# A change to a kernel

A Trainium2 kernel in raw Bass for eight cores. Each change is traced through the code before it is run; then its result is given, and at the end why.

## The inputs

From the reference program:

~~~python
D_MODEL = 1024
BATCH = 2
SEQ = 8192
DEPTH = 1
HEAD_DIM = 64
GRID_W = 64
NA_HEADS = 8
NA_KH_MAX = 8
NA_KW = 16
NA_QCB = NA_KW
NA_SPAN = 2 * NA_KW
SW_HEADS = 8
SW_KV_HEADS = 2
SW_WINDOW = 128
SW_BLOCK = 128
T5_BUCKETS = 32
T5_MAX_DIST = 128
FFN_HIDDEN = -(-8 * D_MODEL // (3 * 256)) * 256
A_W = NA_HEADS * HEAD_DIM
B_QW = SW_HEADS * HEAD_DIM
B_KVW = SW_KV_HEADS * HEAD_DIM
IN_WIDTHS = [A_W, A_W, A_W, B_QW, B_KVW, B_KVW, D_MODEL, D_MODEL]
IN_WIDTH = sum(IN_WIDTHS)
IN_SPLITS = list(np.cumsum(IN_WIDTHS)[:-1])
RMS_EPS = 1e-6
NEG_INF = -1e30
def setup_inputs(seed: int = 0) -> dict:
    key = jax.random.key(seed)
    ks = jax.random.split(key, 18)
    f32 = jnp.float32
    def w(k, shape, fan_in):
        return jax.random.normal(k, shape, f32) * fan_in ** -0.5
    def gain(k, shape):
        return 1.0 + 0.05 * jax.random.normal(k, shape, f32)
    return {
        "x": jax.random.normal(ks[0], (BATCH, SEQ, D_MODEL), f32),
        "norm_mix": gain(ks[1], (DEPTH, D_MODEL)),
        "w_in": w(ks[2], (DEPTH, D_MODEL, IN_WIDTH), D_MODEL),
        "q_norm_a": gain(ks[3], (DEPTH, HEAD_DIM)),
        "k_norm_a": gain(ks[4], (DEPTH, HEAD_DIM)),
        "rpb_a": 0.1 * jax.random.normal(ks[5], (DEPTH, 2 * NA_KH_MAX - 1, 2 * NA_KW - 1, NA_HEADS), f32),
        "q_norm_b": gain(ks[6], (DEPTH, HEAD_DIM)),
        "k_norm_b": gain(ks[7], (DEPTH, HEAD_DIM)),
        "sink_b": 1.0 + 0.5 * jax.random.normal(ks[8], (DEPTH, SW_HEADS), f32),
        "t5_table": 0.1 * jax.random.normal(ks[9], (T5_BUCKETS, SW_HEADS), f32),
        "w_branch_a": w(ks[10], (DEPTH, A_W, D_MODEL), A_W),
        "w_branch_b": w(ks[11], (DEPTH, B_QW, D_MODEL), B_QW),
        "w_out": w(ks[12], (DEPTH, D_MODEL, D_MODEL), D_MODEL),
        "norm_ffn": gain(ks[13], (DEPTH, D_MODEL)),
        "w_gate": w(ks[14], (DEPTH, D_MODEL, FFN_HIDDEN), D_MODEL),
        "w_up": w(ks[15], (DEPTH, D_MODEL, FFN_HIDDEN), D_MODEL),
        "w_down": w(ks[16], (DEPTH, FFN_HIDDEN, D_MODEL), FFN_HIDDEN),
    }
~~~

## The kernel

This version passes the check below. Parts that the changes do not touch are left out, as marked.

~~~python
import numpy as np
import concourse.bass as bass
import concourse.mybir as mybir
from concourse.bass_utils import run_bass_kernel_spmd
F32 = mybir.dt.float32
BF16 = mybir.dt.bfloat16
AF = mybir.ActivationFunctionType
ALU = mybir.AluOpType
AX = mybir.AxisListType
NCORES = 8
D = 1024
T = 8192
TOK = 2048
NT = 16
NE = 20
FF = 2816
NFC = 22
NEG = -30000.0
EPS = 1e-6
HS = 4 * 20 * 16
MYBASE = 17920
SB_TOP = 229376
TOTAL = SB_TOP - MYBASE
_TILE_ORDER = np.arange(128).reshape(2, 8, 8).transpose(1, 0, 2).reshape(128)
def _t5_bucket(rel):
    half = 16
    max_exact = 8
    ret = (rel > 0).astype(np.int32) * half
    n = np.abs(rel)
    large = max_exact + (np.log(np.maximum(n, 1) / max_exact)
                         / np.log(128 / max_exact) * (half - max_exact)).astype(np.int32)
    large = np.minimum(large, half - 1)
    return ret + np.where(n < max_exact, n, large)
# ... lines 34 to 57 left out
def _build_tabB(t5):
    out = np.full((3, 128, 8, 128), NEG, dtype=np.float32)
    k = _TILE_ORDER[:, None]
    q = _TILE_ORDER[None, :]
    for jb in range(3):
        rel = (jb - 1) * 128 + k - q
        ok = np.abs(rel) <= 128
        vals = t5[_t5_bucket(rel), :]
        vals = np.where(ok[:, :, None], vals, np.float32(NEG))
        out[jb] = np.transpose(vals, (0, 2, 1))
    return np.ascontiguousarray(np.transpose(out, (1, 0, 2, 3)).reshape(128, 3 * 1024))
def build_program():
    nc = bass.Bass("TRN2", target_bir_lowering=False)
    PE, DVE, ACT, POOL, SP = nc.tensor, nc.vector, nc.scalar, nc.gpsimd, nc.sync
    def din(name, shape, dt=F32):
        return nc.dram_tensor(name, list(shape), dt, kind="ExternalInput").ap()
# ... lines 74 to 86 left out
    out = nc.dram_tensor("out", [TOK, D], F32, kind="ExternalOutput").ap()
    gts = nc.dram_tensor("gts", [4, 8, 128, 1024], BF16).ap()
    vscr = nc.dram_tensor("vscr", [10, 8, 2, 16, 520], BF16).ap()
    def at(name, shape, dt, rel):
        nbytes = int(np.prod(shape[1:])) * (4 if dt == F32 else 2)
        assert rel % 32 == 0, (name, rel)
        assert rel + nbytes <= TOTAL, (name, rel, nbytes, TOTAL)
        return nc.alloc_sbuf_tensor_at(name, list(shape), dt, offset=MYBASE + rel)
    QAT = at("QAT", [128, NT, 4, 128], BF16, 0)
    QBT = at("QBT", [128, NT, 4, 128], BF16, 16384)
    hT = at("hT", [128, 8, TOK], BF16, 32768)
    KBT = at("KBT", [128, 18 * 128], BF16, 65536)
    VB = at("VB", [128, 18, 2, 65], BF16, 70144)
    tabBsb = at("tabBsb", [128, 3, 1024], BF16, 74848)
    ZA = 80992
    tabAsb = at("tabAsb", [128, 6 * HS], BF16, ZA)
    KAT = at("KAT", [128, 4, NE * 128], BF16, ZA + 15360)
    Z1 = ZA + 35840
    CB = TOTAL - 5216
    gvec = at("gvec", [128, D], F32, CB)
    ident = at("ident", [128, 128], BF16, CB + 4096)
    SM = CB + 4096 + 256
# ... lines 109 to 128 left out
    NV = 5
    vst = [at("vst%d" % i, [128, 8, 65], BF16, Z1 + (51200 + 1056 * i if i < 3 else 33792 + 1056 * (i - 3)))
           for i in range(NV)]
    ZQ = Z1 + 54368
    Wsb["qA"] = at("WqA", [128, 8, 512], BF16, ZQ)
    Wsb["qB"] = at("WqB", [128, 8, 512], BF16, ZQ + 8192)
    ZS = ZQ + 16384
# ... lines 136 to 138 left out
    TAIL = ZS + 16384
# ... lines 140 to 143 left out
    VA = [at("VA%d" % i, [128, 10, 520], BF16, Z1 + 10400 * i) for i in range(2)]
    PT = [at("PT%d" % i, [128, 4, 320], BF16, Z1 + 20800 + 2560 * i) for i in range(6)]
    PR = [at("PR%d" % i, [128, 768], BF16, Z1 + 36160 + 1536 * i) for i in range(3)]
    ot = [at("ot%d" % i, [128, 256], BF16, Z1 + 40768 + 512 * i) for i in range(2)]
    ZG = Z1 + 42080
# ... lines 149 to 153 left out
    WY = [at("WY%d" % i, [128, 8, 128], BF16, wy_at[i]) for i in range(8)]
    ZB = ZA
# ... lines 156 to 158 left out
    ZO = ZB + 18432
    Wout = at("Wout", [128, 8, D], BF16, ZO)
    ZX = ZO + 16384
    xt2 = [at("xt2_%d" % i, [128, D], F32, ZX + 4096 * i) for i in range(4)]
    ZL = ZX + 16384
    gl = [at("gl%d" % i, [128, 1024], BF16, ZL + 2048 * i) for i in range(6)]
    ZF = ZL + 12288
# ... lines 166 to 173 left out
    WGU = [at("WGU%d" % j, [128, 2, 8, 128], BF16, gu_at[j]) for j in range(NFC)]
# ... lines 175 to 181 left out
    WD = [at("WD%d" % j, [128, D], BF16, d_at[j]) for j in range(NFC)]
    ps = nc.alloc_psum_tensor("ps", [128, 4096], F32)
    def bank(k, n=1):
        return ps[:, 512 * k:512 * (k + n)]
    def bankbf(k, n=1):
        return ps[:, 512 * k:512 * (k + n)].bitcast(BF16)
    def sem(name):
        return nc.alloc_semaphore(name)
# ... lines 190 to 195 left out
    s_stat, s_var, s_rsx, s_hs = sem("stat"), sem("var"), sem("rsx"), sem("hs")
    s_xtr, s_hT = sem("xtr"), sem("hT")
    s_vmm, s_vev, s_vone, s_scale = sem("vmm"), sem("vev"), sem("vone"), sem("scale")
    s_vst = [sem("vst%d" % i) for i in range(NV)]
    s_proj, s_vb, s_sq, s_red = sem("proj"), sem("vb"), sem("sq"), sem("red")
    s_rstd, s_qn, s_ttr, s_turn = sem("rstd"), sem("qn"), sem("ttr"), sem("turn")
    s_tab, s_zero = sem("tab"), sem("zero")
    s_qT = [sem("qT%d" % i) for i in range(4)]
# ... lines 204 to 206 left out
    s_wg = [sem("wg%d" % i) for i in range(4)]
    s_gmm, s_tanh, s_sig = sem("gmm"), sem("tanh"), sem("sig")
    s_gst = [sem("gst%d" % i) for i in range(3)]
    s_sB, s_expB, s_mulB, s_pvB = sem("sB"), sem("expB"), sem("mulB"), sem("pvB")
# ... lines 211 to 218 left out
    s_h2, s_h2tr, s_h2T = sem("h2"), sem("h2tr"), sem("h2T")
    s_wgu = [sem("wgu%d" % j) for j in range(11)]
    s_wd = [sem("wd%d" % j) for j in range(6)]
    s_gu, s_silu, s_u, s_dmm, s_fin = sem("gu"), sem("silu"), sem("u"), sem("dmm"), sem("fin")
    s_x2l = [sem("x2l%d" % i) for i in range(2)]
    s_ost = [sem("ost%d" % i) for i in range(2)]
    SPAN = [0, 8, 24, 32]
    CBS = (0, 3, 1, 2)
    VAR = [0, 1, 1, 2]
    NA, NB, NGATE = 80, 48, 64
    unitsA = [(hh, cb, kt) for cb in CBS for hh in range(2) for kt in range(10)]
    KAv = KAT[:].rearrange("p a (k b x c) -> p a k b x c", b=8, x=2, c=16)
    NXP = 7
    VONES = (0, 1, 5, 6, 18, 19)
    def hT_of(e):
        if 2 <= e <= 17:
            return hT, (e - 2) * 128
        return hTh, (e if e < 2 else e - 16) * 128
    def width(m):
        return 1024 if m >= NE else 640 if 1 <= m <= 18 else 512
    def proj_bank(m):
        return (2, 0, 6, 4)[(m - NE) % 4] if m >= NE else 4 if m == 19 else 2 * (m % 2)
    def quads(kt):
        return max(kt - 2, 0), min(kt, 7)
    def pv_unit(j):
        return 10 * (j // 4) + 3 + 2 * (j % 4)
    PV_AT = {n: [j for j in range(32) if pv_unit(j) + 2 == n] for n in range(NA + NB)}
    OT_AT = {n: [j for j in range(32) if pv_unit(j) + 4 == n] for n in range(NA + NB)}
    GMM_AT = {n: range(24 + 3 * n, 27 + 3 * n) for n in range(NA)}
    GMM_AT.update({NA + n: range(264 + 248 * n // NB, 264 + 248 * (n + 1) // NB) for n in range(NB)})
    GATE_AT = {n: [m // 8 for m in GMM_AT[n] if m % 8 == 7] for n in range(NA + NB)}
    LEAD = 5
    FRONT = {e: e + LEAD for e in range(10)}
    FRONT.update({11: 15, 13: 16, 15: 17, 17: 18, 19: 19})
    def gate_bank(g):
        return 2 + g if g < 2 else 6 + g % 2
    NG = 8
    STEPS = [("Y", 0, c) for c in range(8)] + [("Y", 1, 0), ("Y", 1, 1)]
    for x in range(22):
        STEPS += [("X", x // 2, x % 2), ("Y", (10 + x) // 8, (10 + x) % 8)]
    STEPS += [("X", 11, 0), ("X", 11, 1)]
    for j in range(NG):
        STEPS += [("G", 0, j), ("X", 12 + j // 2, j % 2)]
    X2_AT = {STEPS.index(("X", t, 1)) + 6: t + 4 for t in range(NT - 4)}
    H2_AT = {STEPS.index(("X", t, 1)) + 2: t for t in range(NT)}
    TR_AT = {STEPS.index(("X", t, 1)) + 5: t for t in range(NT)}
    AFTER = {u: ([(0, j) for j in range(NG, NFC)] if u == 0 else [(u, j) for j in range(NFC)]) for u in range(4)}
    def pe_program():
        def x_turn(e):
            if e == 0:
                PE.wait_ge(s_ident, 1)
            PE.wait_ge(s_hs, e + 1)
            if e > 0:
                PE.wait_ge(s_hT, e)
            pT = bankbf(4)
            for c in range(8):
                ins = PE.transpose(out=pT[:, c * 128:(c + 1) * 128], in_=hb[e % 4][:, c * 128:(c + 1) * 128],
                                   identity=ident[:])
            ins.then_inc(s_xtr, 1)
        def project(e, group, pb):
            src, c0 = hT_of(e)
            for c in range(8):
                if e == 0 and group == "vA" and c == 4:
                    PE.wait_ge(s_vA2, 16)
                ins = PE.matmul(pb, lhsT=src[:, c, c0:c0 + 128], rhs=Wsb[group][:, c, :], start=(c == 0), stop=(c == 7))
            return ins
        def v_group(e):
            PE.wait_ge(s_hT, e + 1)
            if e == 0:
                PE.wait_ge(s_w["vA"], 16)
            if e >= 2:
                PE.wait_ge(s_vev, e - 1)
            project(e, "vA", bank(6 + e % 2)).then_inc(s_vmm, 1)
        def k_group(e):
            bk = proj_bank(e)
            if e == 0:
                PE.wait_ge(s_w["kA"], 16)
            if e == 19:
                PE.wait_ge(s_hT, NE)
            elif e >= 2:
                PE.wait_ge(s_qn, e - 1)
            ins = project(e, "kA", bank(bk))
            if width(e) == 640:
                if e == 1:
                    PE.wait_ge(s_w["kvB"], 16)
                ins = project(e, "kvB", bank(bk + 1)[:, 0:256])
            ins.then_inc(s_proj, 1)
        def turn(m):
            pT = bankbf(5)
            PE.wait_ge(s_qn, m + 1)
            if m > 0:
                PE.wait_ge(s_turn, m)
            for c in range(width(m) // 128):
                ins = PE.transpose(out=pT[:, c * 128:(c + 1) * 128], in_=qn[m % 3][:, c * 128:(c + 1) * 128],
                                   identity=ident[:])
            ins.then_inc(s_ttr, 1)
        def q_group(tt):
            bk = proj_bank(NE + tt)
            if tt == 0:
                PE.wait_ge(s_hT, NE)
                PE.wait_ge(s_qn, 18)
                PE.wait_ge(s_w["qA"], 32)
            elif tt == 1:
                PE.wait_ge(s_qn, 19)
            elif tt == 2:
                PE.wait_ge(s_vev, NE)
            elif tt == 3:
                PE.wait_ge(s_qn, 20)
                PE.wait_ge(s_turn, 20)
            else:
                PE.wait_ge(s_qn, NE + tt - 3)
            project(tt + 2, "qA", bank(bk))
            if tt == 0:
                PE.wait_ge(s_w["qB"], 32)
            project(tt + 2, "qB", bank(bk + 1)).then_inc(s_proj, 1)
        def scores_A(n):
            hh, cb, kt = unitsA[n]
            q0, q1 = quads(kt)
            nq = 64 * (q1 - q0 + 1)
            b0 = 2 * (n % 2)
            if n == 0:
                PE.wait_ge(s_qn, 34)
            elif n == 1:
                PE.wait_ge(s_tanh, 2)
            else:
                PE.wait_ge(s_expA, n - 1)
            if n < 8:
# ... lines 346 to 350 left out
                    hp = 64 * par
                    k0 = kt * 256 + 4 * SPAN[cb]
                    ins = PE.matmul(bank(b0 + par)[:, pl * nq:(pl + 1) * nq],
                                    lhsT=KAT[hp:hp + 64, p, k0:k0 + 128],
                                    rhs=QAT[hp:hp + 64, 2 * q0:2 * q1 + 2, p, 32 * cb:32 * cb + 32],
                                    start=True, stop=True)
            ins.then_inc(s_sA, 1)
        def values_A(j):
            n = pv_unit(j)
            hh, cb, kt = unitsA[n]
            m, base, bk = j % 4, n - kt, 4 + j % 2
            if j < 2:
                PE.wait_ge(s_qn, 36)
                PE.wait_ge(s_zero, 1)
            else:
                PE.wait_ge(s_oA, j - 1)
            if j % 8 == 0:
                PE.wait_ge(s_va[(j // 8) % 2], 16 * (j // 16 + 1))
            for a, k in enumerate([2 * m + 1, 2 * m + 2, 2 * m, 2 * m + 3]):
                if k != 2 * m:
                    PE.wait_ge(s_mulA, base + k + 1)
                un = base + k
                c0 = {2 * m: 192, 2 * m + 1: 128, 2 * m + 2: 64, 2 * m + 3: 0}[k]
                for h in range(4):
                    hd = 4 * hh + 2 * (h % 2) + h // 2
                    ins = PE.matmul(bank(bk)[:, 65 * (hd % 4):65 * (hd % 4) + 65],
                                    lhsT=PT[un % 6][:, h, c0:c0 + 128],
                                    rhs=VA[(j // 8) % 2][:, k, hd * 65:hd * 65 + 65],
                                    start=(a == 0 and h == 0), stop=(a == 3 and h == 3))
            ins.then_inc(s_pvA, 1)
        def turn_A(j):
            pT = bankbf(4 + j % 2)[:, 528:784]
            PE.wait_ge(s_nA, j + 1)
            for c in range(2):
                ins = PE.transpose(out=pT[:, c * 128:(c + 1) * 128], in_=ot[j % 2][:, c * 128:(c + 1) * 128],
                                   identity=ident[:])
            ins.then_inc(s_otA, 1)
        def gate_product(m):
            g, c = m // 8, m % 8
            q, u = g // 4, g % 4
            if c == 0:
                if u == 0:
                    PE.wait_ge(s_wg[q % 4], 16 * (q // 4 + 1))
                if g < 4:
                    PE.wait_ge(s_qn, 35 if g >= 2 else 33)
                else:
                    PE.wait_ge(s_tanh, g - 1)
            ins = PE.matmul(bank(gate_bank(g)), lhsT=wgr[q % 4][:, c, :], rhs=hT[:, c, u * 512:(u + 1) * 512],
                            start=(c == 0), stop=(c == 7))
            if c == 7:
                ins.then_inc(s_gmm, 1)
        def gate(g):
            for m in range(8 * g, 8 * g + 8):
                gate_product(m)
        def scores_B(n):
            t, j = n // 3, n % 3
            b0 = 2 * (n % 2)
            if n < 2:
                PE.wait_ge(s_expA, 79 + n)
            else:
                PE.wait_ge(s_expB, n - 1)
            for g in range(2):
                ins = PE.matmul(bank(b0 + g), lhsT=KBT[g * 64:(g + 1) * 64, (t + j) * 128:(t + j + 1) * 128],
                                rhs=QBT[g * 64:(g + 1) * 64, t], start=True, stop=True)
            ins.then_inc(s_sB, 1)
        def values_B(t):
            if t == 0:
                PE.wait_ge(s_oA, 32)
                PE.wait_ge(s_vb, 18)
                PE.wait_ge(s_scale, 4)
            else:
                PE.wait_ge(s_oB, t)
            for j in range(3):
                n = 3 * t + j
                PE.wait_ge(s_mulB, n + 1)
                for h in range(8):
                    g = h // 4
                    ins = PE.matmul(bank(4 + g)[:, 65 * (h % 4):65 * (h % 4) + 65],
                                    lhsT=PTb[n % 6][:, h * 128:(h + 1) * 128], rhs=VB[:, t + j, g, :],
                                    start=(j == 0 and h % 4 == 0), stop=(j == 2 and h % 4 == 3))
            ins.then_inc(s_pvB, 1)
        def turn_B(t):
            PE.wait_ge(s_nB, t + 1)
            for r in range(4):
                pT = bankbf(4 + r // 2)[:, 528 + (r % 2) * 128:528 + (r % 2) * 128 + 128]
                ins = PE.transpose(out=pT, in_=otb[t % 2][:, r * 128:(r + 1) * 128], identity=ident[:])
            ins.then_inc(s_otB, 1)
        def branch(u, c):
# ... lines 439 to 441 left out
            if u == 0:
                PE.wait_ge(s_xwy[c], 32 if c < NXP else 16)
            if k < 2:
                PE.wait_ge(s_expB, 47)
            else:
                PE.wait_ge(s_t1, k - 1)
            for p in range(4):
# ... lines 449 to 451 left out
            if k < 2:
                PE.wait_ge(s_expB, 48)
            else:
                PE.wait_ge(s_t2, k - 1)
            for p in range(4):
# ... lines 457 to 459 left out
        def output(t, half):
            u, i = t // 4, t % 4
            if i == 0 and half == 0:
                PE.wait_ge(s_yadd, 8 * u + 8)
                if u == 0:
                    PE.wait_ge(s_wout, 16)
            x = 2 * t + half
            if x < 2:
                PE.wait_ge(s_tanh, 63 + x)
            else:
                PE.wait_ge(s_res, x - 1)
            for k in range(8):
# ... lines 472 to 474 left out
        def h2_turn(t):
            PE.wait_ge(s_h2, t + 1)
            if t < 2:
                PE.wait_ge(s_oB, 16)
            else:
                PE.wait_ge(s_h2T, t - 1)
            pT = bankbf(4 + t % 2)
            for c in range(8):
                ins = PE.transpose(out=pT[:, c * 128:(c + 1) * 128], in_=h2b[t % 2][:, c * 128:(c + 1) * 128],
                                   identity=ident[:])
            ins.then_inc(s_h2tr, 1)
        def gate_up(u, j):
            s, k = j % 2, NFC * u + j
            if k == 0:
                PE.wait_ge(s_t1, 32)
            elif k == 1:
                PE.wait_ge(s_t2, 32)
            else:
                PE.wait_ge(s_u, k - 1)
            if u == 0 and j % 2 == 0:
                PE.wait_ge(s_wgu[j // 2], 32)
            if j == 0:
# ... lines 497 to 510 left out
        x_turn(1)
        for e in range(1, LEAD):
            if e > 1:
                x_turn(e + 1)
            v_group(e)
            if e == 1:
                x_turn(2)
        for e in range(NE):
            if e in FRONT:
                if FRONT[e] + 1 < NE:
                    x_turn(FRONT[e] + 1)
                v_group(FRONT[e])
            if e >= 2:
                turn(e - 2)
            k_group(e)
        for tt in range(NT):
            q_group(tt)
            if tt < 2:
                turn(NE - 2 + tt)
        for g in range(3):
            gate(g)
        for n in range(NA):
            scores_A(n)
            for m in GMM_AT[n]:
                gate_product(m)
            for j in OT_AT[n]:
                turn_A(j)
            for j in PV_AT[n]:
                values_A(j)
        for n in range(NB):
            scores_B(n)
# ... lines 542 to 545 left out
            for j in PV_AT[NA + n]:
                values_A(j)
            if n % 3 == 0 and n >= 6:
                turn_B(n // 3 - 2)
            if n % 3 == 1 and n >= 4:
                values_B(n // 3 - 1)
        turn_B(14)
        for i, (kind, a, b) in enumerate(STEPS):
            if i in TR_AT:
                h2_turn(TR_AT[i])
            if kind == "Y":
                branch(a, b)
            elif kind == "X":
                output(a, b)
            else:
                gate_up(a, b)
            if i == 0:
# ... lines 563 to 565 left out
        for u in range(4):
            for _, j in AFTER[u]:
                gate_up(u, j)
                if u == 0 and j == NG + 2:
                    h2_turn(14)
                    h2_turn(15)
            for i in range(4):
                tile = 4 * u + i
                d0 = 4 + 2 * (i % 2)
                if tile == 0:
                    PE.wait_ge(s_h2T, 16)
                elif tile == 1:
                    PE.wait_ge(s_res, 32)
                else:
                    PE.wait_ge(s_fin, tile - 1)
                for c in range(2):
                    for j in range(NFC):
                        if i == 0 and c == 0:
                            PE.wait_ge(s_u, NFC * u + j + 1)
                        if tile == 0 and c == 0 and j % 4 == 0:
                            PE.wait_ge(s_wd[j // 4], 16 * min(4, NFC - j))
                        ins = PE.matmul(bank(d0 + c), lhsT=uT[j][:, i * 128:(i + 1) * 128],
                                        rhs=WD[j][:, c * 512:(c + 1) * 512], start=(j == 0), stop=(j == NFC - 1))
                ins.then_inc(s_dmm, 1)
    def dve_program():
        def h_scale(e):
            DVE.wait_ge(s_rsx, e + 1)
            if e == 0:
                DVE.wait_ge(s_scale, 2)
            DVE.scalar_tensor_tensor(out=hb[e % 4][:], in0=xt[e % 8][:], scalar=rsx[:, e:e + 1], in1=gvec[:],
                                     op0=ALU.mult, op1=ALU.mult).then_inc(s_hs, 1)
        def h_copy(e):
            dst, c0 = hT_of(e)
            DVE.wait_ge(s_xtr, e + 1)
            DVE.tensor_copy(out=dst[:, :, c0:c0 + 128],
                            in_=bankbf(4).rearrange("p (a t) -> p a t", a=8)).then_inc(s_hT, 1)
        def reduce(m):
            nh = width(m) // 64
            DVE.wait_ge(s_sq, m + 1)
            if m >= 3:
                DVE.wait_ge(s_rstd, m - 2)
            DVE.tensor_reduce(out=ssq[m % 3][:, 0:nh], in_=sq[m % 2][:, 0:nh, :], axis=AX.X,
                              op=ALU.add).then_inc(s_red, 1)
        def normalize(m):
            w, nh, s = width(m), width(m) // 64, m % 3
            DVE.wait_ge(s_rstd, m + 1)
            if width(m) == 640:
                DVE.wait_ge(s_vb, m)
# ... lines 614 to 619 left out
            DVE.tensor_tensor(
                out=(qq[m % 4] if m >= NE else qn[s])[:, 0:w].rearrange("p (h d) -> p h d", d=64),
                in0=bank(proj_bank(m), 2)[:, 0:w].rearrange("p (h d) -> p h d", d=64),
                in1=rstd[s][:, 0:nh].unsqueeze(2).to_broadcast([128, nh, 64]), op=ALU.mult).then_inc(s_qn, 1)
        def weigh_A(n):
            hh, cb, kt = unitsA[n]
# ... lines 626 to 636 left out
            if kt == 2:
                parts = [(12 * 16, 0, 64, 0), (64, 64, 128, 64)]
            elif kt == 7:
                parts = [(0, 0, 128, 0), (16 * 16, 128, 64, 128)]
            for t0, c0, w, s0 in parts:
# ... lines 642 to 644 left out
        def divide_A(j):
            i = j % 2
            ov = bank(4 + i)[:, 0:260].rearrange("p (h d) -> p h d", d=65)
            DVE.wait_ge(s_pvA, j + 1)
            DVE.reciprocal(out=rdenA[i][:].unsqueeze(2), in_=ov[:, :, 64:65]).then_inc(s_recA, 1)
            DVE.wait_ge(s_recA, j + 1)
            if j >= 2:
                DVE.wait_ge(s_otA, j - 1)
            DVE.tensor_tensor(out=ot[i][:].rearrange("p (h d) -> p h d", d=64), in0=ov[:, :, 0:64],
                              in1=rdenA[i][:].unsqueeze(2).to_broadcast([128, 4, 64]),
                              op=ALU.mult).then_inc(s_nA, 1)
        def weigh_B(n):
            t, j = n // 3, n % 3
            DVE.wait_ge(s_expB, n + 1)
            if n == 0:
                DVE.wait_ge(s_tab, 10)
            if n >= 6:
                DVE.wait_ge(s_pvB, n // 3 - 1)
            DVE.tensor_tensor(out=PTb[n % 6][:], in0=PRb[n % 2][:], in1=tabBsb[:, j, :],
                              op=ALU.mult).then_inc(s_mulB, 1)
# ... lines 665 to 680 left out
        def combine(k):
            DVE.wait_ge(s_ya, k + 1)
            DVE.wait_ge(s_gl[k % 6], 16 * (k // 6 + 1))
            if k == 0:
                for i in range(3):
                    DVE.wait_ge(s_gst[i], 16 * len(range(i, NGATE, 3)))
            if k >= 2:
                DVE.wait_ge(s_yadd, k - 1)
# ... lines 689 to 693 left out
        def residual(t, half):
            DVE.wait_ge(s_xmm, 2 * t + half + 1)
            if half == 0:
                DVE.wait_ge(s_xl2[t % 4], 16 * (t // 4 + 1))
            v = xt2[t % 4][:, half * 512:(half + 1) * 512]
            DVE.tensor_tensor(out=v, in0=bank(6 + half), in1=v, op=ALU.add).then_inc(s_res, 1)
        def h2_scale(t):
            DVE.wait_ge(s_rs2, t + 1)
            if t == 0:
                DVE.wait_ge(s_gv, 32)
            if t >= 2:
                DVE.wait_ge(s_h2tr, t - 1)
            DVE.scalar_tensor_tensor(out=h2b[t % 2][:], in0=xt2[t % 4][:], scalar=rs2[:, t:t + 1], in1=gvec[:],
                                     op0=ALU.mult, op1=ALU.mult).then_inc(s_h2, 1)
        def gated(u, j):
            s, k = j % 2, NFC * u + j
            DVE.wait_ge(s_silu, k + 1)
            if j == 0 and u > 0:
                DVE.wait_ge(s_dmm, 4 * u)
            DVE.tensor_tensor(out=uT[j][:], in0=bank(2 * s + 1), in1=sgb[s][:], op=ALU.mult).then_inc(s_u, 1)
# ... lines 714 to 740 left out
        for tt in range(NT):
            reduce(NE + tt)
            normalize(NE - 1 + tt)
            if tt == 2:
                DVE.wait_ge(s_proj, NE)
                for i in (3, 4):
                    DVE.wait_ge(s_vst[i], 16 * len(range(i, NE, NV)))
            if 2 <= tt < 8:
                DVE.memset(PT[tt - 2][:, :, 0:64], 0.0)
# ... lines 750 to 757 left out
        for n in range(NB):
            weigh_B(n)
            for j in PV_AT[NA + n]:
                divide_A(j)
            if n % 3 == 1 and n >= 4:
                divide_B(n // 3 - 1)
        for i, (kind, a, b) in enumerate(STEPS):
            if i in H2_AT:
                h2_scale(H2_AT[i])
            if kind == "Y":
                combine(8 * a + b)
            elif kind == "X":
                residual(a, b)
            else:
                gated(a, b)
            if i == 0:
                divide_B(15)
        for u in range(4):
            for _, j in AFTER[u]:
                gated(u, j)
                if u == 0 and j == NG:
                    h2_scale(15)
            for i in range(4):
# ... lines 781 to 785 left out
    def act_program():
        def x_square(e):
            if e < NXP:
                ACT.wait_ge(s_xwy[e], 16)
            else:
                ACT.wait_ge(s_xld[e % 8], 16 * ((e - NXP) // 8 + 1))
            if e >= 4:
                ACT.wait_ge(s_xtr, e - 3)
            ACT.activation(out=hb[e % 4][:], in_=xt[e % 8][:], func=AF.Square,
                           accum_out=ssqx[:, e:e + 1]).then_inc(s_stat, 1)
        def v_copy(e):
            i = e % NV
            ACT.wait_ge(s_vmm, e + 1)
            if e >= NV:
                ACT.wait_ge(s_vst[i], 16 * (e // NV))
            ACT.activation(out=vst[i][:, :, 0:64], in_=bank(6 + e % 2).rearrange("p (h d) -> p h d", d=64),
                           func=AF.Copy).then_inc(s_vev, 1)
        def square(m):
            w, nh = width(m), width(m) // 64
            ACT.wait_ge(s_proj, m + 1)
            if m == 0:
                ACT.wait_ge(s_ones, 2)
            if m >= 2:
                ACT.wait_ge(s_red, m - 1)
            ACT.activation(out=sq[m % 2][:, 0:nh, 0:64],
                           in_=bank(proj_bank(m), 2)[:, 0:w].rearrange("p (h d) -> p h d", d=64),
                           func=AF.Square).then_inc(s_sq, 1)
            if width(m) == 640:
                ACT.activation(out=VB[:, m - 1, :, 0:64],
                               in_=bank(proj_bank(m) + 1)[:, 128:256].rearrange("p (h d) -> p h d", d=64),
                               func=AF.Copy).then_inc(s_vb, 1)
        def turned(m):
            pT = bankbf(5)
            ACT.wait_ge(s_ttr, m + 1)
            if m == 0:
                ACT.wait_ge(s_scale, 3)
            ins = ACT.activation(out=KAv[:, :, m // 2, :, m % 2, :],
                                 in_=pT[:, 0:512].rearrange("p (a b c) -> p a b c", b=8, c=16),
                                 func=AF.Copy, scale=qsA[:, 0:1])
            if width(m) == 640:
                ins = ACT.activation(out=KBT[:, (m - 1) * 128:m * 128], in_=pT[:, 512:640],
                                     func=AF.Copy, scale=qsB[:, 0:1])
            ins.then_inc(s_turn, 1)
        def exp_A(n):
            q0, q1 = quads(unitsA[n][2])
            nq = 64 * (q1 - q0 + 1)
            ACT.wait_ge(s_sA, n + 1)
            if n >= 3:
                ACT.wait_ge(s_mulA, n - 2)
            ACT.activation(out=PR[n % 3][:, 0:4 * nq].rearrange("p (b x) -> p b x", b=2),
                           in_=bank(2 * (n % 2), 2).rearrange("p (b x) -> p b x", b=2)[:, :, 0:2 * nq],
                           func=AF.Exp).then_inc(s_expA, 1)
        def out_A(j):
            hh, cb, kt = unitsA[pv_unit(j)]
            m = j % 4
            ACT.wait_ge(s_otA, j + 1)
            ACT.activation(out=QAT[:, 4 * m:4 * m + 4, 2 * hh:2 * hh + 2, 32 * cb:32 * cb + 32].rearrange("p t a x -> p a t x"),
                           in_=bankbf(4 + j % 2)[:, 528:784].rearrange("p (a t x) -> p a t x", a=2, x=32),
                           func=AF.Copy).then_inc(s_oA, 1)
        def gate_tanh(g):
            ACT.wait_ge(s_gmm, g + 1)
            if g >= 3:
                ACT.wait_ge(s_sig, g - 2)
            ACT.activation(out=th[g % 3][:], in_=bank(gate_bank(g)), func=AF.Tanh, scale=0.5).then_inc(s_tanh, 1)
        def exp_B(n):
            b0 = 2 * (n % 2)
            ACT.wait_ge(s_sB, n + 1)
            if n >= 2:
                ACT.wait_ge(s_mulB, n - 1)
            ACT.activation(out=PRb[n % 2][:], in_=bank(b0, 2), func=AF.Exp).then_inc(s_expB, 1)
        def out_B(t):
            ACT.wait_ge(s_otB, t + 1)
            ACT.activation(
                out=QBT[:, t].rearrange("p (b i) q -> p b i q", b=2),
                in_=bankbf(4, 2).rearrange("p (b x) -> p b x", b=2)[:, :, 528:784].rearrange(
                    "p b (i q) -> p b i q", i=2),
                func=AF.Copy).then_inc(s_oB, 1)
        def x2_square(t):
            ACT.wait_ge(s_res, 2 * t + 2)
            if t == 0:
                ACT.wait_ge(s_pvB, 16)
            if t >= 2:
                ACT.wait_ge(s_h2tr, t - 1)
            ACT.activation(out=h2b[t % 2][:], in_=xt2[t % 4][:], func=AF.Square,
                           accum_out=ssq2[:, t:t + 1]).then_inc(s_sq2, 1)
        def h2_copy(t):
            ACT.wait_ge(s_h2tr, t + 1)
            ACT.activation(out=hT[:, :, t * 128:(t + 1) * 128],
                           in_=bankbf(4 + t % 2).rearrange("p (a t) -> p a t", a=8), func=AF.Copy).then_inc(s_h2T, 1)
        def table_step(k):
            if k == 0:
                ACT.wait_ge(s_cst, 16)
                ACT.activation(out=sinkexp[:], in_=cst[:, 4:12], func=AF.Exp).then_inc(s_tab, 1)
            elif k < 7:
                if k == 1:
                    ACT.wait_ge(s_tabA, 16)
                v = tabAsb[:, (k - 1) * HS:k * HS]
                ACT.activation(out=v, in_=v, func=AF.Exp).then_inc(s_tab, 1)
            else:
                if k == 7:
                    ACT.wait_ge(s_tabB, 16)
                v = tabBsb[:, k - 7, :]
                ACT.activation(out=v, in_=v, func=AF.Exp).then_inc(s_tab, 1)
        def silu(u, j):
            s, k = j % 2, NFC * u + j
            ACT.wait_ge(s_gu, k + 1)
            if k >= 2:
                ACT.wait_ge(s_u, k - 1)
            ACT.activation(out=sgb[s][:], in_=bank(2 * s), func=AF.Silu).then_inc(s_silu, 1)
        for e in range(4):
            x_square(e)
        for e in range(LEAD):
            v_copy(e)
            x_square(e + 4)
        for e in range(NE):
            if e in FRONT:
                v_copy(FRONT[e])
            if e >= 2:
                turned(e - 2)
            if e in FRONT and FRONT[e] + 4 < NE:
                x_square(FRONT[e] + 4)
            square(e)
        for tt in range(NT):
            square(NE + tt)
            if tt < 2:
                turned(NE - 2 + tt)
            if 1 <= tt <= 10:
                table_step(tt - 1)
        for g in range(3):
            gate_tanh(g)
        ACT.wait_ge(s_hT, NE)
        for i in range(NV):
            ACT.wait_ge(s_vst[i], 16 * len(range(i, NE, NV)))
        for n in range(NA):
            exp_A(n)
            for g in GATE_AT[n]:
                gate_tanh(g)
            for j in OT_AT[n]:
                out_A(j)
        ACT.wait_ge(s_mulA, NA)
        for n in range(NB):
# ... lines 927 to 929 left out
            for j in OT_AT[NA + n]:
                out_A(j)
            if n % 3 == 0 and n >= 6:
                out_B(n // 3 - 2)
        out_B(14)
        for i, (kind, a, b) in enumerate(STEPS):
            if i in TR_AT:
                h2_copy(TR_AT[i])
            if kind == "X" and b == 1:
                x2_square(a)
            elif kind == "G":
                silu(a, b)
            if i == 2:
                out_B(15)
        for u in range(4):
            for _, j in AFTER[u]:
                silu(u, j)
                if u == 0 and j == NG + 2:
                    h2_copy(14)
                    h2_copy(15)
    def pool_program():
        def load_w(k, part=0, parts=1):
            n = 8 // parts
            src = w_grp[k].rearrange("p (c n) -> p c n", c=8)
            POOL.dma_start(out=Wsb[k][:, part * n:(part + 1) * n, :], in_=src[:, part * n:(part + 1) * n, :]
                           ).then_inc(s_vA2 if k == "vA" and part == 1 else s_w[k], 16)
        def load_x(e):
            POOL.dma_start(out=xt[e][:], in_=xe[e * 128:(e + 1) * 128, :]).then_inc(s_xwy[e], 16)
        def x_rstd(e):
            POOL.wait_ge(s_stat, e + 1)
            POOL.tensor_scalar(out=rsx[:, e:e + 1], in0=ssqx[:, e:e + 1], scalar1=1.0 / D, scalar2=EPS,
                               op0=ALU.mult, op1=ALU.add).then_inc(s_var, 1)
            POOL.wait_ge(s_var, e + 1)
            POOL.tensor_tensor(out=rsx[:, e:e + 1], in0=rsx[:, e:e + 1], in1=mhalf[:, 0:1],
                               op=ALU.pow).then_inc(s_rsx, 1)
        def v_ones(e):
            if e >= NV:
                POOL.wait_ge(s_vst[e % NV], 16 * (e // NV))
            if e == 0:
                POOL.wait_ge(s_cst, 16)
                POOL.wait_ge(s_ones, 2 + NV)
            POOL.tensor_copy(out=vst[e % NV][:, :, 64:65],
                             in_=vms[:, e:e + 1].unsqueeze(1).to_broadcast([128, 8, 1])).then_inc(s_vone, 1)
        def rsqrt(m):
            nh, s = width(m) // 64, m % 3
            POOL.wait_ge(s_red, m + 1)
            if m >= 3:
                POOL.wait_ge(s_qn, m - 2)
            POOL.tensor_tensor(out=rstd[s][:, 0:nh], in0=ssq[s][:, 0:nh], in1=mhalf[:, 0:nh],
                               op=ALU.pow).then_inc(s_rstd, 1)
        def load_wg(q):
            if q >= 4:
                POOL.wait_ge(s_gmm, 4 * (q - 3))
            POOL.dma_start(out=wgr[q % 4][:].rearrange("p c n -> p (c n)"), in_=w_gt[q]).then_inc(s_wg[q % 4], 16)
        def gate_sig(g):
            q, u = g // 4, g % 4
            if u == 0 and q + 3 < 16:
                load_wg(q + 3)
            POOL.wait_ge(s_tanh, g + 1)
            if g >= 3:
                POOL.wait_ge(s_gst[g % 3], 16 * (g // 3))
            POOL.tensor_scalar(out=sg[g % 3][:], in0=th[g % 3][:], scalar1=0.5, scalar2=0.5,
                               op0=ALU.mult, op1=ALU.add).then_inc(s_sig, 1)
        def load_wy(k):
            POOL.dma_start(out=WY[k][:].rearrange("p c n -> p (c n)"), in_=w_y[k]).then_inc(s_xwy[k], 16)
        def load_gu(j):
            POOL.dma_start(out=WGU[j][:].rearrange("p a c n -> p (a c n)"), in_=w_gu[j]).then_inc(s_wgu[j // 2], 16)
        def load_wd(j):
            POOL.dma_start(out=WD[j][:], in_=w_dn[j]).then_inc(s_wd[j // 4], 16)
        def y_add(k):
            POOL.wait_ge(s_t2, k + 1)
            if k % 8 == 0 and k >= 16:
                POOL.wait_ge(s_xmm, k - 8)
            POOL.tensor_tensor(out=yT[(k // 8) % 2][:, k % 8, :], in0=t1s[k % 2][:], in1=t2s[k % 2][:],
                               op=ALU.add).then_inc(s_yadd, 1)
        def x2_rstd(t):
            POOL.wait_ge(s_sq2, t + 1)
            POOL.tensor_scalar(out=rs2[:, t:t + 1], in0=ssq2[:, t:t + 1], scalar1=1.0 / D, scalar2=EPS,
                               op0=ALU.mult, op1=ALU.add).then_inc(s_var2, 1)
            POOL.wait_ge(s_var2, t + 1)
            POOL.tensor_tensor(out=rs2[:, t:t + 1], in0=rs2[:, t:t + 1], in1=mhalf[:, 0:1],
                               op=ALU.pow).then_inc(s_rs2, 1)
        load_x(0)
        load_w("vA", 0, 2)
        load_x(1)
        load_w("vA", 1, 2)
        POOL.memset(identf[:], 0.0).then_inc(s_setp, 1)
        POOL.wait_ge(s_setp, 1)
        POOL.affine_select(out=identf[:], in_=identf[:], pattern=[[-1, 128]], compare_op=ALU.not_equal, fill=1.0,
                           base=0, channel_multiplier=1).then_inc(s_setp, 1)
        POOL.memset(mhalf[:], -0.5).then_inc(s_setp, 2)
        for e in range(2, 4):
            load_x(e)
        for i in range(2):
            POOL.memset(sq[i][:, :, 64:65], 64.0 * EPS).then_inc(s_ones, 1)
        for i in range(NV):
            POOL.memset(vst[i][:, :, 64:65], 1.0).then_inc(s_ones, 1)
        POOL.wait_ge(s_setp, 4)
        x_rstd(0)
        load_x(4)
        load_x(5)
        x_rstd(1)
        load_w("kA")
        load_x(6)
        load_w("kvB")
        x_rstd(2)
        x_rstd(3)
        for e in range(LEAD):
            if e in VONES:
                v_ones(e)
            x_rstd(e + 4)
        for e in range(NE):
            if e in FRONT:
                if FRONT[e] + 4 < NE:
                    x_rstd(FRONT[e] + 4)
                if FRONT[e] in VONES:
                    v_ones(FRONT[e])
            rsqrt(e)
            if 2 <= e < 10 and e % 2 == 0:
                load_w("qA" if e < 6 else "qB", (e // 2 - 1) % 2, 2)
            if e == 12:
                POOL.dma_start(out=tabAsb[:], in_=tabA).then_inc(s_tabA, 16)
                POOL.dma_start(out=tabBsb[:].rearrange("p a b -> p (a b)"), in_=tabB).then_inc(s_tabB, 16)
        POOL.wait_ge(s_proj, NE)
        for i in range(NV):
            POOL.wait_ge(s_vst[i], 16 * len(range(i, NE, NV)))
        for q in range(3):
            load_wg(q)
        for tt in range(NT):
# ... lines 1059 to 1061 left out
        for n in range(NA):
            for g in GATE_AT[n]:
                gate_sig(g)
            if n == 8:
                POOL.wait_ge(s_qn, 36)
                POOL.wait_ge(s_turn, NE)
            if n >= 8 and n % 4 == 0 and n < 40:
                load_wy((n - 8) // 4)
            if n in (48, 60):
                load_gu(0 if n == 48 else 1)
        for n in range(NB):
            for g in GATE_AT[NA + n]:
# ... lines 1074 to 1079 left out
        for i, (kind, a, b) in enumerate(STEPS):
            if kind == "Y":
                y_add(8 * a + b)
            elif kind == "X" and b == 1:
                x2_rstd(a)
            if i == 5:
# ... lines 1086 to 1089 left out
            for u, at_step in enumerate((13, 23, 39)):
                if i == at_step:
                    POOL.wait_ge(s_yb, 8 * u + 8)
                if i in (at_step, at_step + 2):
                    load_gu(9 + 2 * u + (i - at_step) // 2)
            if kind == "G" and b < 7:
                if b == 0:
                    POOL.wait_ge(s_yb, 32)
# ... lines 1098 to 1111 left out
    def sp_program():
        def x_load(e):
            SP.wait_ge(s_hs, e - 4)
            SP.dma_start(out=xt[e % 8][:], in_=xe[e * 128:(e + 1) * 128, :]).then_inc(s_xld[e % 8], 16)
        def v_store(e):
            SP.wait_ge(s_vev, e + 1)
            if e in VONES:
                SP.wait_ge(s_vone, VONES.index(e) + 1)
            SP.dma_start(out=vscr[e // 2, :, e % 2],
                         in_=vst[e % NV][:].rearrange("p h d -> p (h d)")).then_inc(s_vst[e % NV], 16)
        def q_transpose(tt):
            SP.wait_ge(s_qn, NE + tt + 1)
            for i, dst in enumerate((QAT, QBT)):
                SP.dma_start(out=dst[:, tt], in_=qq[tt % 4][:, 512 * i:512 * i + 512],
                             transpose=True).then_inc(s_qT[tt % 4], 16)
        def va_load(k):
            c0 = 4 * SPAN[CBS[k]]
            if k >= 2:
                SP.wait_ge(s_pvA, 8 * (k - 1))
            SP.dma_start(
                out=VA[k % 2][:], in_=vscr.rearrange("k b h c x -> k (b h c) x")[:, c0:c0 + 128].rearrange(
                    "k n x -> n k x")).then_inc(s_va[k % 2], 16)
        def gate_store(g):
            q, u = g // 4, g % 4
            SP.wait_ge(s_sig, g + 1)
            SP.dma_start(out=gts[u, q // 2][:, (q % 2) * 512:(q % 2) * 512 + 512],
                         in_=sg[g % 3][:]).then_inc(s_gst[g % 3], 16)
        def gate_load(k):
            u, c = k // 8, k % 8
            if k >= 6:
                SP.wait_ge(s_t2, k - 5)
            for g in (8 * c + u, 8 * c + 4 + u):
                SP.wait_ge(s_gst[g % 3], 16 * (g // 3 + 1))
            SP.dma_start(out=gl[k % 6][:], in_=gts[u, c]).then_inc(s_gl[k % 6], 16)
        def x2_load(t):
            if t >= 4:
                SP.wait_ge(s_st2[t % 4], 16 * (t // 4))
                SP.wait_ge(s_h2, t - 3)
            SP.dma_start(out=xt2[t % 4][:], in_=xe[(t + 2) * 128:(t + 3) * 128, :]).then_inc(s_xl2[t % 4], 16)
        def x2_store(t):
            SP.wait_ge(s_res, 2 * t + 2)
            SP.dma_start(out=out[t * 128:(t + 1) * 128, :], in_=xt2[t % 4][:]).then_inc(s_st2[t % 4], 16)
        def x2t_load(tile):
            if tile < 2:
                SP.wait_ge(s_st2[tile], 64)
                SP.wait_ge(s_h2, 16)
            else:
                SP.wait_ge(s_ost[tile % 2], 16 * (tile // 2))
            SP.dma_start(out=x2t[tile % 2][:], in_=out[tile * 128:(tile + 1) * 128, :]).then_inc(s_x2l[tile % 2], 16)
        SP.dma_start(out=grow[:], in_=gmix).then_inc(s_gv, 16)
        SP.dma_start(out=cst[:], in_=consts).then_inc(s_cst, 16)
        x_load(7)
        for e in range(LEAD):
            v_store(e)
            x_load(e + 8)
        for e in range(NE):
            if e in FRONT:
                v_store(FRONT[e])
                if FRONT[e] + 8 < NE:
                    x_load(FRONT[e] + 8)
        SP.wait_ge(s_proj, NE)
        for i in range(NV):
            SP.wait_ge(s_vst[i], 16 * len(range(i, NE, NV)))
        va_load(0)
        SP.wait_ge(s_hs, NE)
        for tt in range(NT):
# ... lines 1178 to 1192 left out
        for n in range(NB):
# ... lines 1194 to 1197 left out
            if n in (6, 10, 14, 18):
                x2_load((n - 6) // 4)
            if n >= 24 and n % 4 == 0:
                gate_load((n - 24) // 4)
        for i, (kind, a, b) in enumerate(STEPS):
            if kind == "Y":
                if 8 * a + b + 6 < 32:
                    gate_load(8 * a + b + 6)
            elif kind == "X" and b == 1:
                x2_store(a)
            if i in X2_AT:
# ... lines 1209 to 1218 left out
    PT_DONE = [max(j for j in range(32) if pv_unit(j) // 10 == n // 10 and pv_unit(j) - 3 <= n <= pv_unit(j)) + 1
# ... lines 1220 to 1226 left out
_CACHE = {}
def _host_inputs(x, norm_mix, w_in, q_norm_a, k_norm_a, rpb_a, q_norm_b, k_norm_b, sink_b, t5_table,
# ... lines 1229 to 1232 left out
    def cols(a, b):
        return f(wi[:, :, a:b].transpose(1, 0, 2)).reshape(128, -1)
# ... lines 1235 to 1254 left out
    for c in range(NCORES):
# ... lines 1256 to 1258 left out
        for i, a in enumerate((q_norm_a, k_norm_a, q_norm_b, k_norm_b)):
            consts[:, i] = np.tile(f(a[0]).reshape(64), 2)
# ... lines 1261 to 1287 left out
~~~

## The check

Each version is built for the chip and then run in the instruction-level simulator with its race detector on. The run must end, and the outputs must be finite and agree with the reference within bounds. A version can fail by a data race, a semaphore race, a deadlock, NaN or inf, wrong values, a read of memory that it has not written, or a refusal by the build. The simulator fills memory that was never written with NaN and refuses most reads of bytes that still belong to an earlier tile.

## Change 1, to the kernel above

~~~diff
--- before.py
+++ after.py
@@ -228,7 +228,7 @@
     NA, NB, NGATE = 80, 48, 64
     unitsA = [(hh, cb, kt) for cb in CBS for hh in range(2) for kt in range(10)]
     KAv = KAT[:].rearrange("p a (k b x c) -> p a k b x c", b=8, x=2, c=16)
-    NXP = 7
+    NXP = 8
     VONES = (0, 1, 5, 6, 18, 19)
     def hT_of(e):
         if 2 <= e <= 17:
@@ -237,7 +237,9 @@
     def width(m):
         return 1024 if m >= NE else 640 if 1 <= m <= 18 else 512
     def proj_bank(m):
-        return (2, 0, 6, 4)[(m - NE) % 4] if m >= NE else 4 if m == 19 else 2 * (m % 2)
+        return (2, 0, 4, 6)[(m - NE) % 4] if m >= NE else (0, 4, 2)[m % 3]
+    def value_bank(e):
+        return 5 + e % 2 if e < LEAD else 6
     def quads(kt):
         return max(kt - 2, 0), min(kt, 7)
     def pv_unit(j):
@@ -247,11 +249,15 @@
     GMM_AT = {n: range(24 + 3 * n, 27 + 3 * n) for n in range(NA)}
     GMM_AT.update({NA + n: range(264 + 248 * n // NB, 264 + 248 * (n + 1) // NB) for n in range(NB)})
     GATE_AT = {n: [m // 8 for m in GMM_AT[n] if m % 8 == 7] for n in range(NA + NB)}
-    LEAD = 5
-    FRONT = {e: e + LEAD for e in range(10)}
-    FRONT.update({11: 15, 13: 16, 15: 17, 17: 18, 19: 19})
+    LEAD = 7
+    FRONT = {}
+    for e in range(NE):
+        if (NE - LEAD) * (e + 1) // NE > len(FRONT):
+            FRONT[e] = LEAD + len(FRONT)
+    XSTEP = {FRONT[e] + 1: e for e in FRONT}
+    assert len(FRONT) == NE - LEAD and all(e <= FRONT[e] for e in FRONT)
     def gate_bank(g):
-        return 2 + g if g < 2 else 6 + g % 2
+        return 2 + g if g < 4 else 6 + g % 2
     NG = 8
     STEPS = [("Y", 0, c) for c in range(8)] + [("Y", 1, 0), ("Y", 1, 1)]
     for x in range(22):
@@ -270,7 +276,9 @@
             PE.wait_ge(s_hs, e + 1)
             if e > 0:
                 PE.wait_ge(s_hT, e)
-            pT = bankbf(4)
+            if XSTEP.get(e, 0) >= 4:
+                PE.wait_ge(s_turn, XSTEP[e] - 3)
+            pT = bankbf(7)
             for c in range(8):
                 ins = PE.transpose(out=pT[:, c * 128:(c + 1) * 128], in_=hb[e % 4][:, c * 128:(c + 1) * 128],
                                    identity=ident[:])
@@ -286,17 +294,19 @@
             PE.wait_ge(s_hT, e + 1)
             if e == 0:
                 PE.wait_ge(s_w["vA"], 16)
-            if e >= 2:
+            if e >= LEAD:
+                PE.wait_ge(s_vev, e)
+            elif e >= 2:
                 PE.wait_ge(s_vev, e - 1)
-            project(e, "vA", bank(6 + e % 2)).then_inc(s_vmm, 1)
+            project(e, "vA", bank(value_bank(e))).then_inc(s_vmm, 1)
         def k_group(e):
             bk = proj_bank(e)
             if e == 0:
                 PE.wait_ge(s_w["kA"], 16)
-            if e == 19:
-                PE.wait_ge(s_hT, NE)
-            elif e >= 2:
-                PE.wait_ge(s_qn, e - 1)
+            if e == 1:
+                PE.wait_ge(s_vev, LEAD - 1)
+            elif e >= 3:
+                PE.wait_ge(s_qn, e - 2)
             ins = project(e, "kA", bank(bk))
             if width(e) == 640:
                 if e == 1:
@@ -304,8 +314,9 @@
                 ins = project(e, "kvB", bank(bk + 1)[:, 0:256])
             ins.then_inc(s_proj, 1)
         def turn(m):
-            pT = bankbf(5)
+            pT = bankbf(7)
             PE.wait_ge(s_qn, m + 1)
+            PE.wait_ge(s_hT, min(max(FRONT[e] for e in FRONT if e <= m + 3) + 2, NE))
             if m > 0:
                 PE.wait_ge(s_turn, m)
             for c in range(width(m) // 128):
@@ -321,9 +332,9 @@
             elif tt == 1:
                 PE.wait_ge(s_qn, 19)
             elif tt == 2:
+                PE.wait_ge(s_qn, 20)
+            elif tt == 3:
                 PE.wait_ge(s_vev, NE)
-            elif tt == 3:
-                PE.wait_ge(s_qn, 20)
                 PE.wait_ge(s_turn, 20)
             else:
                 PE.wait_ge(s_qn, NE + tt - 3)
@@ -360,7 +371,7 @@
             hh, cb, kt = unitsA[n]
             m, base, bk = j % 4, n - kt, 4 + j % 2
             if j < 2:
-                PE.wait_ge(s_qn, 36)
+                PE.wait_ge(s_tanh, 3 + j)
                 PE.wait_ge(s_zero, 1)
             else:
                 PE.wait_ge(s_oA, j - 1)
@@ -391,8 +402,8 @@
             if c == 0:
                 if u == 0:
                     PE.wait_ge(s_wg[q % 4], 16 * (q // 4 + 1))
-                if g < 4:
-                    PE.wait_ge(s_qn, 35 if g >= 2 else 33)
+                if g < 6:
+                    PE.wait_ge(s_qn, (33, 35, 36)[g // 2])
                 else:
                     PE.wait_ge(s_tanh, g - 1)
             ins = PE.matmul(bank(gate_bank(g)), lhsT=wgr[q % 4][:, c, :], rhs=hT[:, c, u * 512:(u + 1) * 512],
@@ -520,13 +531,13 @@
                 if FRONT[e] + 1 < NE:
                     x_turn(FRONT[e] + 1)
                 v_group(FRONT[e])
-            if e >= 2:
-                turn(e - 2)
+            if e >= 3:
+                turn(e - 3)
             k_group(e)
         for tt in range(NT):
             q_group(tt)
-            if tt < 2:
-                turn(NE - 2 + tt)
+            if tt < 3:
+                turn(NE - 3 + tt)
         for g in range(3):
             gate(g)
         for n in range(NA):
@@ -598,7 +609,7 @@
             dst, c0 = hT_of(e)
             DVE.wait_ge(s_xtr, e + 1)
             DVE.tensor_copy(out=dst[:, :, c0:c0 + 128],
-                            in_=bankbf(4).rearrange("p (a t) -> p a t", a=8)).then_inc(s_hT, 1)
+                            in_=bankbf(7).rearrange("p (a t) -> p a t", a=8)).then_inc(s_hT, 1)
         def reduce(m):
             nh = width(m) // 64
             DVE.wait_ge(s_sq, m + 1)
@@ -798,7 +809,7 @@
             ACT.wait_ge(s_vmm, e + 1)
             if e >= NV:
                 ACT.wait_ge(s_vst[i], 16 * (e // NV))
-            ACT.activation(out=vst[i][:, :, 0:64], in_=bank(6 + e % 2).rearrange("p (h d) -> p h d", d=64),
+            ACT.activation(out=vst[i][:, :, 0:64], in_=bank(value_bank(e)).rearrange("p (h d) -> p h d", d=64),
                            func=AF.Copy).then_inc(s_vev, 1)
         def square(m):
             w, nh = width(m), width(m) // 64
@@ -815,7 +826,7 @@
                                in_=bank(proj_bank(m) + 1)[:, 128:256].rearrange("p (h d) -> p h d", d=64),
                                func=AF.Copy).then_inc(s_vb, 1)
         def turned(m):
-            pT = bankbf(5)
+            pT = bankbf(7)
             ACT.wait_ge(s_ttr, m + 1)
             if m == 0:
                 ACT.wait_ge(s_scale, 3)
@@ -900,15 +911,15 @@
         for e in range(NE):
             if e in FRONT:
                 v_copy(FRONT[e])
-            if e >= 2:
-                turned(e - 2)
+            if e >= 3:
+                turned(e - 3)
             if e in FRONT and FRONT[e] + 4 < NE:
                 x_square(FRONT[e] + 4)
             square(e)
         for tt in range(NT):
             square(NE + tt)
-            if tt < 2:
-                turned(NE - 2 + tt)
+            if tt < 3:
+                turned(NE - 3 + tt)
             if 1 <= tt <= 10:
                 table_step(tt - 1)
         for g in range(3):
@@ -1029,10 +1040,11 @@
         load_x(4)
         load_x(5)
         x_rstd(1)
+        load_x(6)
         load_w("kA")
-        load_x(6)
+        x_rstd(2)
+        load_x(7)
         load_w("kvB")
-        x_rstd(2)
         x_rstd(3)
         for e in range(LEAD):
             if e in VONES:
@@ -1160,7 +1172,6 @@
             SP.dma_start(out=x2t[tile % 2][:], in_=out[tile * 128:(tile + 1) * 128, :]).then_inc(s_x2l[tile % 2], 16)
         SP.dma_start(out=grow[:], in_=gmix).then_inc(s_gv, 16)
         SP.dma_start(out=cst[:], in_=consts).then_inc(s_cst, 16)
-        x_load(7)
         for e in range(LEAD):
             v_store(e)
             x_load(e + 8)
~~~

### Trace

**Step 1. The hunks in order.**
- `NXP` 7→8: tile 7 of x comes from POOL on `s_xwy[7]`.
- `proj_bank`: (0,4,2)[m%3] for K, (2,0,4,6) for Q. `value_bank`: 5/6, then 6.
- `LEAD` 7, computed `FRONT`, new `XSTEP`, `gate_bank` 2..5 for g<4.
- `x_turn`, `turn`, `h_copy`, `turned`: bank 7; added waits on `s_turn` and `s_hT`.
- `v_group`, `k_group`, `q_group`: new `s_vev`/`s_qn` waits.
- `values_A`, `gate_product`: first waits altered.
- PE and ACT loops: turns lag by 3.
- `v_copy`: `value_bank`.
- POOL start: `load_x(6)`, `load_x(7)` and `x_rstd(2)` are reordered; SP drops `x_load(7)`.

**Step 2. FRONT by hand.** An entry appears where 13(e+1)//20 grows: 1→7, 3→8, 4→9, 6→10, 7→11, 9→12, 10→13, 12→14, 13→15, 15→16, 16→17, 18→18, 19→19. That is 13 entries, so both assertions hold. PE's lead turns x through tile 7; step 1 then runs `x_turn(8)` and `v_group(7)`, and step 18 runs `x_turn(19)`. No tile is skipped. `k_group(e)` follows a `v_group` of at least tile e, which waits `s_hT` ≥ e+1; at e=19, `v_group(19)` asks for 20. This replaces the removed `s_hT, NE` wait.

**Step 3. NXP.** Does `s_xld` still count right? SP now loads tiles 8..14 in the lead and 15..19 through FRONT. `x_square(8)` and `x_square(15)` want 16 from first loads; `x_square(16)` wants 32 from the second load in slot 0. `x_square(7)` uses `s_xwy[7]` ≥ 16. `branch` wants `32 if c < NXP`, so c=7 wants 32: `load_x(7)` plus `load_wy(7)` at n=36. The second increment lies far behind ACT's wait, since `load_wy` follows POOL's `s_turn, NE`. POOL writes xt[7] before any other use; `x_load(15)` waits `s_hs` ≥ 11, past `h_scale(7)`.

**Step 4. Lead queues.** `x_load(14)` waits `s_hs` ≥ 10. `h_scale(9)` needs `x_square(9)`, which follows `v_copy(5)` and needs tile 9; `x_load(9)` sits earlier on SP. `v_copy(5)` reuses vst[0] after `v_store(0)`. POOL's `v_ones(5)` also waits for that store, and `v_store(5)` waits `s_vone` ≥ 3. `x_rstd(2)`, now before `load_x(7)`, needs only tile 2, already loaded. No circle appears on printed queues.

**Step 5. Value banks.** Tiles 0,2,4,6 use bank 5 and 1,3,5 use bank 6. `k_group(1)` writes banks 4 and 5 with `PE.wait_ge(s_vev, LEAD - 1)`, a wait for 6 only. Can ACT still be reading tile 6 from bank 5? The count 6 covers copies 0..5, so this line alone leaves copy 6 open. On the same PE queue, however, step 1 first runs `v_group(7)`, whose `PE.wait_ge(s_vev, e)` wants 7. That covers copy 6, and `k_group(1)` lies behind it. From tile 7 on only bank 6 is used, and waiting for e covers every earlier copy.

**Step 6. K banks.** m=0 uses bank 0, m=1 uses 4/5, m=2 uses 2/3, and m=3 returns to 0/1. `k_group(3)` waits `s_qn` ≥ 1, so normalize(0) has read bank 0; tile 11 waits 9, covering tile 8; tile 19 waits 17, covering tile 16. ACT's VB read of the second bank is covered because `normalize` waits `s_vb, m` for width 640. Square precedes through `s_sq`, `s_red` and `s_rstd`.

**Step 7. Bank 7, written by two kinds of transpose.** At step 3, `x_turn(9)` waits `s_hT` 9; `turn(0)` then waits for min(8+2,20)=10, so `h_copy(9)` has finished. At step 4, `x_turn(10)` waits `s_turn` ≥ 1, covering turn(0). At step 10, `x_turn(14)` waits 7; turns 0..6 are the ones issued by step 9. At step 19 no x turn remains, and turn(16) wants `s_hT` 20. In steps without a FRONT entry, `s_turn, m` orders successive turns. Reads by DVE and ACT therefore alternate with PE writes.

**Step 8. Can these waits close a circle?** `turned(e-3)` sits in ACT step e, before `square(e)`; `turn(e-3)` sits before `k_group(e)`. It needs normalize(e-3), whose square belongs to step e-3. `x_turn` needs `turned(e-4)`, from ACT step e-1. The new `s_hT` wait needs `h_copy(FRONT[e]+1)` without passing through work that awaits this turn. DVE's front loop is in lines 714 to 740, left out; if it put that copy behind `reduce(e)`, a cycle would result. Those lines cannot be judged. The printed queues contain no cycle.

**Step 9. Q banks.** tt=0 takes 2/3: last K tile 17, wait 18. tt=1 takes 0/1: tile 18, wait 19. tt=2 takes 4/5: tile 19, wait 20. tt=3 takes 6/7: all 20 value copies and 20 turns. `turn(19)` follows `q_group(2)` and precedes `q_group(3)`; ACT runs `turned(19)` after `square(22)`, which needs only `q_group(2)`. From tt=4, `s_qn` ≥ NE+tt-3 covers tt-4. The qn ring has three slots; its reuse wait is in the partly omitted `normalize`.

**Step 10. Gates and attention.** Gates 0,1 use banks 2,3 after tt=12: 33. Gates 2,3 use 4,5 after tt=14: 35. Gates 4,5 use 6,7 after tt=15: 36. Gate 6 waits `s_tanh` 5, covering gate 4. `values_A(0)` takes bank 4 after tanh 3, so gate 2 is read; `values_A(1)` takes bank 5 after tanh 4, gate 3. Gate 3's last product is m=31 at n=2, while values start at n=5 and n=7, so PE issues them first. `scores_A(0)` wants 34 for banks 0/1 (tt=13); `scores_A(1)` wants tanh 2. `output` waits tanh 63 and 64 for banks 6 and 7, matching gates 62 and 63.

**Step 11. Legality.** Every PSUM reader is ACT or DVE, which the Trainium skill permits; POOL touches none. No allocation grows. kA and kvB lie in separate banks, so one group's start does not clear the other's bits, by the skill's zero-region rule.

**Step 12. Forecast.** Nothing printed fails. The riskiest access is `k_group(1)` on bank 5, closed by `v_group(7)`'s wait for 7; next is bank 7, closed by the added `s_hT` and `s_turn` waits. The remaining doubt is the unseen DVE order. A pass is expected.

Verdict before the run: it passes the check (chance of passing: 79 in 100).

### Result

The version passed the check. It also gave the right result on a Trainium2 chip.

## Why change 1 passed

A near version failed with a data race:

~~~text
PsumBankConflict: PSUM bank conflict (core 0): PE WRITE(ps) and the earlier Activation READ(ps) both use PSUM bank 5, partitions 0-31, and nothing orders them: the earlier instruction is Activation instruction #17 and engine PE is only synchronized with Activation instructions through #15.
Prior Instruction I-8517 : ACT Activation out=[dt.bfloat16@vst1_84_set:[[520, 128], [65, 8], [1, 64]]] in=[dt.float32@ps_set+2560:[[4096, 128], [1, 512]], 0, 1, 0] func=ActivationFunctionType.Copy  update:S[vev]++1
[cut]
~~~

From that version to this one:

~~~diff
--- before.py
+++ after.py
@@ -295,5 +295,5 @@
             if e == 0:
                 PE.wait_ge(s_w["vA"], 16)
-            if e > LEAD:
+            if e >= LEAD:
                 PE.wait_ge(s_vev, e)
             elif e >= 2:
~~~

The riskiest place is `k_group(1)`, whose kvB product writes bank 5 although tile 6's values were put there: `value_bank(6)` is 5. Its own wait, `PE.wait_ge(s_vev, LEAD - 1)`, asks for 6, which covers copies 0 to 5. What closes it is `if e >= LEAD: PE.wait_ge(s_vev, e)`. Step 1 runs `v_group(7)` before `k_group(1)` on the PE queue, and e = 7 asks for 7, so copy 6 has completed.

With `e > LEAD`, e = 7 falls to the branch that asks for `e - 1` = 6. The message fits. The earlier read is of `ps` at element 2560, and 2560/512 = 5, into `vst1`, which is 6 % 5: `v_copy(6)`. After four squares the ACT lead alternates copy and square, so copy e is #5 + 2e: copy 5 is #15, copy 6 is #17, exactly the two numbers reported. The PE write is cut from the message, but the printed queue leaves only one: after `v_group(6)`, the kvB product of `k_group(1)` is PE's only write to bank 5 before `v_group(8)` waits for 8.

The deciding rule, from the message, is that two engines' uses of one bank and partitions must be ordered. The PSUM page states the same by bank and quadrant. In the unmodified kernel `v_group` wrote banks 6 and 7, away from bank 5.

The trace in hindsight. Step 5 decided it: it saw that the count 6 leaves copy 6 open and found the wait for 7 that closes it. Three phrases are false, all harmless. Step 1 calls `load_x(7)` reordered; the diff adds it to the POOL queue, in place of SP's `x_load(7)`. Step 9: "square(22), which needs only q_group(2)"; `square` also waits `s_red` for m - 1 = 21, which is met by `reduce(20)`. Step 4: `x_rstd(2)` "needs only tile 2"; its wait is `s_stat` at 3, three squares, tiles 0 to 2. Step 8 rested on the left-out DVE front loop and step 9 left the `qn` reuse wait to the partly omitted `normalize`; the pass settles both doubts for the checker, and the chip result was right.

To carry over. When a change moves buffers between PSUM banks, count which read each semaphore value covers at the first new use of a bank, including waits that earlier instructions on the same PE queue have already passed.
